# A change to a kernel

A Trainium2 kernel in raw Bass. Each change is traced through the code before it is run; then its result is given, and at the end why.

## The inputs

From the reference program:

~~~python
D_MODEL = 1024
BATCH = 1
SEQ = 256
DEPTH = 2
D_FF = 2816
FFN_HALF = 0.5
DN_HEAD_DIM = 128
DN_HEADS = D_MODEL // 128
DN_WIDTH = DN_HEADS * DN_HEAD_DIM
DN_CONV = 4
DN_CHUNK = 64
SB_HEAD_DIM = 128
SB_HEADS = D_MODEL // 128
SB_WIDTH = SB_HEADS * SB_HEAD_DIM
SB_BLOCK = 128
IN_SIZES = (3 * DN_WIDTH, DN_WIDTH, DN_HEADS, DN_HEADS, SB_WIDTH, SB_WIDTH, SB_WIDTH, D_MODEL, D_MODEL)
N_IN = 4 * DN_WIDTH + 2 * DN_HEADS + 3 * SB_WIDTH + 2 * D_MODEL
RMS_EPS = 1e-6
L2_EPS = 1e-6
HEAD_DIM = 64
MLA_HEADS = 6
MLA_NOPE = 64
MLA_ROPE = 32
MLA_V = 64
MLA_Q_RANK = 256
MLA_KV_RANK = 128
ROPE_THETA = 10000.0
MLA_Q_BLOCK = 128
MOBA_HEADS = 6
MOBA_BLOCK = 256
MOBA_TOPK = 3
MOBA_Q_CHUNK = 32
DIL_PATTERNS = ((128, 1), (512, 4), (2048, 16))
DIL_GROUP_HEADS = 4
DIL_HEADS = DIL_GROUP_HEADS * len(DIL_PATTERNS)
N_ALIBI = DIL_HEADS + MOBA_HEADS
N_BRANCHES = 3
NORM_EPS = 1e-6
NEG_INF = -1e30
MLA_IN = MLA_Q_RANK + MLA_KV_RANK + MLA_ROPE
MLA_OUT = MLA_HEADS * MLA_V
def setup_inputs(seed=0):
    out = dict(first_inputs(seed))
    for name, value in second_inputs(seed + 1).items():
        if name != "x":
            out[name + "_2"] = value
    return out
def setup_inputs(seed=0):
    import zlib
    import numpy as np
    out = dict(_drawn_inputs(seed))
    spreads = {}
    factors = {'ffn1_norm_2': 8.0,
     'mix_norm_2': 8.0,
     'q_norm_2': 8.0,
     'kv_norm_2': 8.0,
     'ffn2_norm_2': 8.0,
     'final_norm_2': 5.171}
    for name, (base, spread) in spreads.items():
        noise = np.random.default_rng([zlib.crc32(name.encode()), seed]).standard_normal(out[name].shape)
        drawn = base * np.exp(spread * noise) if base else spread * noise
        out[name] = jnp.asarray(drawn.astype(out[name].dtype))
    for name, factor in factors.items():
        out[name] = (out[name] * factor).astype(out[name].dtype)
    return out
~~~

## The kernel

This version passes the check below. Parts that the changes do not touch are left out, as marked.

~~~python
from contextlib import ExitStack
import numpy as np
import concourse.bass as bass
from concourse import mybir
F32 = mybir.dt.float32
F32R = mybir.dt.float32r
ACT = mybir.ActivationFunctionType
ALU = mybir.AluOpType
AX = mybir.AxisListType
ds = bass.ds
P = 128
D = 1024
KC = D // P
T = 256
NT = T // P
# ... lines 16 to 24 left out
def const_table():
# ... lines 26 to 48 left out
    tiles = [(0, 0), (1, 0), (1, 1)]
# ... lines 50 to 55 left out
    at, where = 0, {}
# ... lines 57 to 91 left out
        self.base, self.loads, self.items, self.before = base, list(loads), items, before
# ... lines 93 to 120 left out
def build(nc, a, consts_dram, out_dram):
    where = const_table()[1]
    ncol = max(b for _, b in where.values())
    with ExitStack() as ctx:
        top = [(nc.sbuf_base + 63) // 64 * 64]
        def put(name, shape, dt=F32, at=None):
            here = top[0] if at is None else at
            t = nc.alloc_sbuf_tensor_at(name, [P] + shape, dt, offset=here)
            size = 4 * int(np.prod(shape))
            if at is None:
                top[0] = (here + size + 63) // 64 * 64
            assert here + size <= nc.sbuf_usable_end, (name, here + size, nc.sbuf_usable_end)
            return t
# ... lines 134 to 162 left out
        C = {k: consts[:, lo:hi] for k, (lo, hi) in where.items()}
        ident, ones = C["ident"], C["ones"]
        bank = [ctx.enter_context(nc.psum_tensor(f"bank{b}", [P, 512], F32)) for b in range(8)]
# ... lines 166 to 222 left out
        def cols(w, at, n=256):
# ... lines 224 to 231 left out
        def split_hi(act, p, j):
# ... lines 233 to 235 left out
            act.activation(w_hi[slot][:, 0:n], raw[slot][:, 0:n], ACT.Copy).then_inc(s_hi, 1)
# ... lines 237 to 245 left out
        def first_tokens(pe, p, q):
            for t in range(NT):
                for j in range(2):
# ... lines 249 to 251 left out
                    hi, lo = slot_view(w_hi[j], KC, n), slot_view(w_lo[j], KC, n)
# ... lines 253 to 261 left out
        def features(pe, slot, out, in_hi, in_lo, k=KC, n=256, off=0, m=P):
            hi = slot_view(w_hi[slot][:, off:off + k * n], k, n)
            lo = slot_view(w_lo[slot][:, off:off + k * n], k, n)
# ... lines 265 to 269 left out
        def by_tiles(pe, p, j, out, in_hi, in_lo, ready, count):
            slot = j % RING
            pe.wait_ge(s_lo, p.base + (j + 1 + START))
            hi, lo = slot_view(w_hi[slot], KC, 256), slot_view(w_lo[slot], KC, 256)
# ... lines 274 to 280 left out
        def tokens(pe, slot, out, in_hi, in_lo, k=KC, n=256, off=0):
            hi = slot_view(w_hi[slot][:, off:off + k * n], k, n)
            lo = slot_view(w_lo[slot][:, off:off + k * n], k, n)
# ... lines 284 to 301 left out
        def update_dve(dve, q, c, order, done, scale):
# ... lines 303 to 307 left out
            dve.scalar_tensor_tensor(out=x[:, t, half(n)], in0=bank[2 * t + n][:, :], scalar=scale,
                                     in1=x[:, t, half(n)], op0=ALU.mult, op1=ALU.add).then_inc(s_x, 1)
# ... lines 310 to 314 left out
        def gain_dve(dve, q, c, order):
# ... lines 316 to 318 left out
            dve.tensor_tensor(xg[:, c, :], x[:, t, half(n)], gain[:, half(n)], ALU.mult).then_inc(s_xg, 1)
        def low_dve(dve, q, c, order):
            src, hi, lo = turned_x(order, c)
            dve.wait_ge(s_xhi, 4 * q + (c + 1))
            dve.tensor_tensor(lo, src, hi.bitcast(F32), ALU.subtract).then_inc(s_xlo, 1)
        def high_act(act, q, c, order):
            src, hi, _ = turned_x(order, c)
            act.wait_ge(s_xT, 4 * q + (c + 1))
            act.activation(hi, src, ACT.Copy).then_inc(s_xhi, 1)
# ... lines 328 to 356 left out
        def first_ffn_act(act, p):
# ... lines 358 to 360 left out
            act.activation(first_rows(w_hi, 0), first_rows(raw, 0), ACT.Copy).then_inc(s_first_hi, 1)
            high_act(act, 0, 1, BY_HALVES)
            act.wait_ge(loaded[0], p.loaded(0))
            act.activation(first_rows(w_hi, 1), first_rows(raw, 1), ACT.Copy).then_inc(s_hi, 1)
# ... lines 365 to 371 left out
        def first_ffn_dve(dve, p, update):
# ... lines 373 to 390 left out
            dve.reciprocal(rstd[:, :], root[:, :]).then_inc(s_rstd, 1)
# ... lines 392 to 410 left out
        def to_ffn_dve(dve, q, p, update):
# ... lines 412 to 426 left out
            dve.reciprocal(rstd[:, :], root[:, :]).then_inc(s_rstd, 1)
# ... lines 428 to 441 left out
        def vecs_dve(dve):
# ... lines 443 to 449 left out
            dve.tensor_copy(neg_r[:, :], C["sb_neg"]).then_inc(s_masks, 1)
        def chunk_square_act(act, q, c):
            t, n = BY_ROWS[c]
            act.wait_ge(s_x, 4 * q + (c + 1))
            act.activation(squared[:, t, half(n)], x[:, t, half(n)], ACT.Square,
                           accum_out=squares[:, c:c + 1]).then_inc(s_sq, 1)
# ... lines 456 to 475 left out
        def mean_square_dve(dve, q, t):
            dve.wait_ge(s_sq, mixers(q) + (2 * t + 1))
            dve.tensor_scalar(mean_square[:, t:t + 1], squares[:, 2 * t:2 * t + 1], 1.0 / D, EPS, ALU.mult,
                              ALU.add).then_inc(s_base, 1)
        def scaled_gain_dve(dve, q, t):
# ... lines 481 to 485 left out
            for n in range(2):
                dve.scalar_tensor_tensor(out=xg[:, 2 * t + n, :], in0=x[:, t, half(n)], scalar=rstd[:, t:t + 1],
                                         in1=gain[:, half(n)], op0=ALU.mult, op1=ALU.mult).then_inc(s_xg, 1)
# ... lines 489 to 531 left out
        def ffn_pe(pe, p, q, f):
            early = f == 0
            def gate_up(u, h, t, j, slot, first):
# ... lines 535 to 538 left out
                hi, lo = slot_view(w_hi[slot], 4, 512), slot_view(w_lo[slot], 4, 512)
# ... lines 540 to 566 left out
            def down(kk, t, n, slot, par, start, stop):
                hi, lo = slot_view(w_hi[slot], 2, D), slot_view(w_lo[slot], 2, D)
# ... lines 569 to 601 left out
        def ffn_act(act, p, q, f):
# ... lines 603 to 611 left out
            def hi_hidden(u, par):
                act.wait_ge(s_hT, f * UNITS + (u + 1))
                act.activation(hid_hi[par][:, :, :], pair[6 + par], ACT.Copy).then_inc(s_hhi, 1)
            def next_hi(j, slot, n_loaded):
                act.wait_ge(loaded[slot], n_loaded)
                act.wait_ge(s_used, p.freed(j))
                act.activation(w_hi[slot][:, :], raw[slot][:, :], ACT.Copy).then_inc(s_hi, 1)
# ... lines 619 to 639 left out
        def ffn_dve(dve, p, q, f):
            def lo(j, slot):
# ... lines 642 to 644 left out
            def hide(u, t):
                dve.wait_ge(s_gact, (f * UNITS + u) * 2 + (t + 1))
                dve.scalar_tensor_tensor(out=hidden[:, t, :], in0=bank[gate_bank(u) + t][:, 256:512], scalar=rstd[:, t:t + 1],
                                         in1=gate_act[:, t, :], op0=ALU.mult, op1=ALU.mult).then_inc(s_hid[t], 1)
# ... lines 649 to 674 left out
        def out_pe(pe, p, j0, ready, count, sizes):
            first = [sum(sizes[:i]) for i in range(len(sizes))]
            last = len(sizes) - 1
            def part(i, kk, t, n):
                slot = (j0 + i) % RING
                hi, lo = slot_view(w_hi[slot], sizes[i], D), slot_view(w_lo[slot], sizes[i], D)
# ... lines 681 to 838 left out
        def bring_phase(sp, p, parts, before=None):
# ... lines 840 to 1010 left out
        def stick_scores_pe(pe, l, r):
# ... lines 1012 to 1016 left out
            for i in range(2):
# ... lines 1018 to 1023 left out
                pe.matmul(b[:, 256:384], sk_[:, h, P:T], sq_[:, h, P:T], start=False, stop=False,
                          skip_group_check=True).then_inc(s_z, 1)
# ... lines 1026 to 1034 left out
        def stick_out_pe(pe, l, r):
            wait_read(pe, l, SBV[r])
            for i in range(2):
# ... lines 1038 to 1041 left out
                pe.matmul(b[:, 128:256], v[:, 1, :], w[:, 256:384], start=False, stop=True,
                          skip_group_check=True).then_inc(s_pv, 1)
# ... lines 1044 to 1124 left out
        def mixer1_act(act, pm, po, q, l):
# ... lines 1126 to 1135 left out
            for j, (kind, arg) in enumerate(pm.items):
# ... lines 1137 to 1165 left out
                elif kind == "ba":
                    act.activation(ba_rows[0:16, :], b[0:16, 0, :], ACT.Copy).then_inc(s_read, 1)
                elif kind in ("sbq", "sbk"):
# ... lines 1169 to 1173 left out
                    act.activation(sb_root[:, :], sb_ss[:, :], ACT.Sqrt, bias=eps_col[:, 1:2]).then_inc(s_sbroot, 1)
                elif kind == "sbv":
                    i = SBV.index(j)
                    act.activation(sv[:, :, 256 * i:256 * i + 256], b, ACT.Copy).then_inc(s_read, 1)
                elif kind == "gb":
                    i = j - GB0
                    act.activation(gate_b[:, 2 * i:2 * i + 2, :], b, ACT.Copy).then_inc(s_read, 1)
# ... lines 1181 to 1207 left out
        def delta_gates_act(act, l):
# ... lines 1209 to 1216 left out
            act.activation(small["ninv"][:, :, :], small["ssk"][:, :, :], ACT.Ln,
                           bias=eps_col[:, 0:1]).then_inc(s_sm_a, 1)
        def delta_decays_act(act, l):
            act.wait_ge(s_sm_d, l * 3 + 3)
            act.activation(small["egc"][:, :, :], small["gcum"][:, :, :], ACT.Exp)
            act.activation(small["kend"][:, :, :], small["kend"][:, :, :], ACT.Exp).then_inc(s_sm_a, 1)
        def decays_act(act, l, p):
# ... lines 1224 to 1226 left out
            act.activation(De[p % 2][:, :, :], De[p % 2][:, :, :], ACT.Exp).then_inc(s_De, 1)
        def row_decays_act(act, l, G):
# ... lines 1229 to 1231 left out
            act.activation(egb[:, :, :], b4[2], ACT.Exp).then_inc(s_egb, 1)
        def stick_logs_act(act, l, r):
# ... lines 1234 to 1242 left out
            act.activation(both[:, :, :], both[:, :, :], ACT.Ln, bias=eps_col[:, 2:3]).then_inc(s_ln, 1)
        def stick_weights_act(act, l, r):
            for i in range(2):
                act.wait_ge(s_R, l * 8 + (2 * r + i + 1))
                act.activation(sticks[r % 2][:, i, :], stick_bank(r, i)[:, 0:384], ACT.Exp).then_inc(s_w, 1)
        def stick_out_act(act, l, r):
            for i in range(2):
                h = 2 * r + i
                act.wait_ge(s_pv, l * 8 + (h + 1))
                act.activation(ob_hi[:, h, :], stick_bank(r, i)[:, 0:256], ACT.Copy).then_inc(s_obhi, 1)
# ... lines 1253 to 1287 left out
        def out1_act(act, po, l):
            for i in range(4):
                act.wait_ge(s_mg, l * 4 + (i + 1))
                act.activation(xn_hi[:, 2 * i:2 * i + 2, :], gate_b[:, 2 * i:2 * i + 2, :],
                               ACT.Copy).then_inc(s_mhi, 1)
# ... lines 1293 to 1295 left out
        def mixer1_dve(dve, pm, po, q, l):
            dve.wait_ge(s_rest, 16 * n_rest)
            for j, (kind, arg) in enumerate(pm.items):
# ... lines 1299 to 1327 left out
                if kind == "b":
# ... lines 1329 to 1332 left out
                    dve.tensor_tensor(gate_b[:, 2 * i:2 * i + 2, :], pair[j % 2], gate_b[:, 2 * i:2 * i + 2, :],
                                      ALU.mult).then_inc(s_readv, 1)
# ... lines 1335 to 1358 left out
        def kq_sums_dve(dve, l, n):
            dst = small[("ssk", "ssq")[n // 4]][:, :, 2 * (n % 4):2 * (n % 4) + 2]
            dve.wait_ge(s_ksq, l * 8 + (n + 1))
            dve.tensor_reduce(dst, kq_sq[:, :, :].rearrange("p (c h) n -> p c h n", c=NT), AX.X,
                              ALU.add).then_inc(s_kss, 1)
        def delta_gates_dve(dve, l, j):
            ba = bank[6][:, 64:96].rearrange("p (c h) -> p c h", c=2)
            if j == 6:
                dve.wait_ge(s_bat, l + 1)
                dve.tensor_scalar(small["u"][:, :, 0:HEADS], ba[:, :, 0:HEADS], -1.0, None, ALU.mult)
                dve.tensor_tensor(small["u"][:, :, HEADS:2 * HEADS], ba[:, :, HEADS:2 * HEADS],
                                  dta[:, 0, l:l + 1, :].to_broadcast([P, 2, HEADS]), ALU.add).then_inc(s_sm_d, 1)
            if j == 8:
# ... lines 1372 to 1375 left out
                dve.scalar_tensor_tensor(out=small["graw"][:, :, :], in0=small["softp"][:, :, HEADS:2 * HEADS],
                                         scalar=-1.0, in1=small["alog_e"][:, 0:1, :].to_broadcast([P, 2, HEADS]),
                                         op0=ALU.mult, op1=ALU.mult).then_inc(s_sm_d, 1)
# ... lines 1379 to 1415 left out
        def sb_sums_dve(dve, l, n):
            dve.wait_ge(s_sbsq, l * 8 + (n + 1))
            dve.tensor_reduce(sb_ss[:, :], sb_sq[:, :, :], AX.X, ALU.add).then_inc(s_sbss, 1)
        def sb_scale_dve(dve, l, j, n):
# ... lines 1420 to 1424 left out
            dve.tensor_tensor(sb_tok[n % 2][:, :, :].rearrange("p t (h n) -> p (t h) n", h=2), b4[j % 2],
                              bc(sb_rn[:, :], P), ALU.mult).then_inc(s_readv, 1)
        def sb_ready_dve(dve, l, n):
# ... lines 1428 to 1431 left out
            dve.tensor_scalar(dst, pair[5], vecs[0][:, l, col:col + 1], float(P) ** 0.5 if is_k else 1.0, ALU.mult,
                              ALU.mult).then_inc(s_sbr, 1)
        def stick_softplus_dve(dve, l, r):
            dve.wait_ge(s_ln, l * 4 + (r + 1))
            for i in range(2):
                w = sticks[r % 2][:, i, :]
                dve.scalar_tensor_tensor(out=w, in0=stick_bank(r, i)[:, 0:384], scalar=0.0, in1=w,
                                         op0=ALU.max, op1=ALU.add).then_inc(s_sp, 1)
# ... lines 1440 to 1445 left out
        def delta_dve(dve, l, step):
            def wait_pe(n):
                dve.wait_ge(s_dnp, l * 10 + n)
            if step == 1:
# ... lines 1450 to 1453 left out
                dve.tensor_scalar(Ui[64:96, :, :, 96:128], out[64:96], -1.0, None, ALU.mult).then_inc(s_dnd, 1)
            if step == 2:
                wait_pe(K0T)
                for i in range(2):
                    ins = dve.tensor_tensor(kT[:, 4 * i:4 * i + 4, tok(0)], b4[(2, 5)[i]],
                                            bc(small["kend"][:, 0, 4 * i:4 * i + 4], P), ALU.mult)
                ins.then_inc(s_dnd, 1)
            if step == 3:
                wait_pe(L6B)
                for c in range(NT):
                    ins = dve.tensor_scalar(Ui[0:64, c, :, 64:128], small_blocks(3 + c, 64)[0:64, 0], -1.0, None,
                                            ALU.mult)
                ins.then_inc(s_dnd, 1)
            if step == 6:
                wait_pe(KS)
                for h in range(HEADS):
                    r1 = vT[:, h, tok(1)]
                    ins = dve.scalar_tensor_tensor(out=r1, in0=b4[(3, 4)[h // 4]][:, h % 4, :],
                                                   scalar=small["negc"][:, 1, h:h + 1], in1=r1,
                                                   op0=ALU.mult, op1=ALU.add)
                ins.then_inc(s_dnd, 1)
            if step == 8:
                dve.wait_ge(s_osq, l * 4 + 4)
                dve.tensor_scalar(small["rso"][:, :, :], small["ssq"][:, :, :], P * EPS, P * EPS * EPS, ALU.mult, ALU.add)
                for c in range(NT):
                    dve.tensor_reduce(small["sso"][:, c, :], o_sq[c][:, :, :], AX.X, ALU.add)
                dve.drain()
                dve.scalar_tensor_tensor(out=small["rso"][:, :, :], in0=small["sso"][:, :, :], scalar=1.0 / P,
                                         in1=small["rso"][:, :, :], op0=ALU.mult, op1=ALU.add).then_inc(s_oss, 1)
            if step == 9:
                dve.wait_ge(s_oroot, l + 1)
                dve.reciprocal(small["rso"][:, :, :], small["sso"][:, :, :])
                dve.drain()
                wait_read(dve, l, Z[3])
                for g in range(2):
                    for h in range(4 * g, 4 * g + 4):
                        for c in range(NT):
                            o = b4[((2, 5), (3, 4))[c][h // 4]][:, h % 4, :]
                            z = (zs_first if h < 4 else zs)[:, c, P * h:P * h + P]
                            ins = dve.scalar_tensor_tensor(out=z, in0=o, scalar=small["rso"][:, c, h:h + 1], in1=z,
                                                           op0=ALU.mult, op1=ALU.mult)
                    ins.then_inc(s_on, 1)
            if step == 11:
                out_gain = vecs[0][:, l, V_DN_OUT:V_DN_OUT + 1]
                for i in range(4):
                    dve.wait_ge(s_oat, l * 2 + (i // 2 + 1))
                    src, s = pair[(6, 7, 2, 3)[i]], slice(2 * i, 2 * i + 2)
                    dve.tensor_scalar(oa_hi[:, s, :], src, out_gain, None, ALU.mult)
                    dve.drain()
                    dve.scalar_tensor_tensor(out=oa_lo[:, s, :], in0=src, scalar=out_gain,
                                             in1=oa_hi[:, s, :].bitcast(F32), op0=ALU.mult,
                                             op1=ALU.subtract).then_inc(s_oalo, 1)
        def out1_dve(dve, pm, po, l):
            split_lo(dve, po, 2)
            for i in range(4):
                s = slice(2 * i, 2 * i + 2)
# ... lines 1510 to 1514 left out
                dve.tensor_tensor(gate_a[:, s, :], pair[4 + i], gate_a[:, s, :], ALU.mult)
                dve.drain()
                dve.tensor_tensor(gate_b[:, s, :], gate_a[:, s, :], gate_b[:, s, :], ALU.add).then_inc(s_mg, 1)
# ... lines 1518 to 1526 left out
        def mixer1_pool(pool, l):
            for p in range(4):
# ... lines 1529 to 1532 left out
                pool.tensor_tensor(gt[p % 2][:, :, :], over(C["triu"], 4),
                                   bc(small["graw"][:, c, 4 * G:4 * G + 4], P), ALU.mult).then_inc(s_gt, 1)
            for G in range(2):
# ... lines 1536 to 1538 left out
                pool.tensor_tensor(qd, qd, egb[:, :, :], ALU.mult).then_inc(s_qd, 1)
            solve_pool(pool, l)
        def solve_pool(pool, l):
# ... lines 1542 to 1548 left out
            for j in range(31):
# ... lines 1550 to 1552 left out
                pool.tensor_tensor(t, Ed[0:n, j, j + 1:32].unsqueeze(2).to_broadcast([n, m, k]),
                                   Xd[0:n, j, 0:k].unsqueeze(1).to_broadcast([n, m, k]), ALU.mult)
# ... lines 1555 to 1564 left out
        v2 = put("values2", [NT, 24 * 64], at=shared + 24576)
        mob = put("moba_qk", [6, T], at=shared + 36864)
        dil = put("dil_qk", [12, T], at=shared + 43008)
        qm = put("mla_q", [6, T], at=shared + 55296)
        km = put("mla_k", [6, T], at=shared + 61440)
        o_mob = [put(f"o_mob{i}", [3, T], F32R, at=shared + 67584 + 3072 * i) for i in range(2)]
        o_mla = [put(f"o_mla{i}", [3, T], F32R, at=shared + 73728 + 3072 * i) for i in range(2)]
        o_dil = [put(f"o_dil{i}", [2, T], F32R, at=shared + 36864 + 2048 * i) for i in range(2)]
        turned = put("turned", [2, T], at=shared + 40960)
        S = put("scores", [3, 384], at=shared + 79872)
# ... lines 1575 to 1583 stand in the diff
        linv = put("latent_inv", [2, T], at=shared + 63488)
        c_hi = put("latent_hi", [3, T], F32R, at=shared + 73728)
        c_lo = put("latent_lo", [3, T], F32R, at=shared + 76800)
        merged2 = put("merged2", [KC, T], at=shared + 43008)
# ... lines 1588 to 1592 left out
        s_lroot = sem("latent_root")
# ... lines 1594 to 1599 left out
        s_rope = sem("rope_done")
        s_A = sem("unit_scores")
        s_B = sem("unit_max")
        s_C = sem("unit_exp")
        s_D = sem("unit_probs")
        s_E = sem("unit_transposed")
        s_F = sem("unit_copied")
        s_E8 = sem("ninth_tile_transposed")
        s_F8 = sem("ninth_tile_copied")
        s_G = sem("unit_out")
        s_H = sem("unit_out_hi")
        s_L = sem("unit_out_lo")
# ... lines 1612 to 1615 left out
        KINDS2 = [k for k, _ in MIX2]
        MOB0, CKV, DIL0, UQ, UKV, GATE0 = (KINDS2.index(k) for k in ("mob", "ckv", "dil", "uq", "kv", "gate"))
        DV = [j for j, k in enumerate(KINDS2) if k == "dv"]
# ... lines 1619 to 1621 left out
        def wait_bank2(pe, l, j):
            former = max(i for i in range(j) if bank2(i) == bank2(j) and i not in (UQ, UKV))
            pe.wait_ge(s2_read, l * READ2 + sum(1 for i in range(former + 1) if i not in (UQ, UKV)))
        def turned_tile(k):
            at = P * (k % 4) if k < 8 else 3 * P
            return bank[(6, 2, 5)[k // 4]][:, at:at + P]
        BR_BANKS = ((4, 5, 6), (7, 0, 1), (2, 3, 4), (5, 6, 7))
        def unit_plan():
# ... lines 1630 to 1639 stand in the diff
                    h = 4 * g + i
                    lo = 64 * (h % 2)
                    heads.append((dil[lo:lo + 64, h // 2, :], dil[lo:lo + 64, 6 + h // 2, :], 768 + 64 * h, table,
                                  slopes[h]))
# ... lines 1644 to 1649 stand in the diff
            bring_gain(sp, pm, a["mix_norm_2"][l])
            if l == 0:
                sp.wait_ge(s_on, 2 * LAYERS)
                sp.dma_start(consts[:, where["causal"][0]:ncol], consts_dram[:, where["causal"][0]:ncol]
# ... lines 1654 to 1661 left out
            def way_out(kind, at, slot):
                v = slot_view(slot, KC, 256)
                if kind in ("out", "out_half"):
                    return out_rows(a["w_out_2"][l], slot, at, 2 if kind == "out" else 1)
                return [(v[:, 0:3, :], cols(a["w_br_mla_2"][l], at)), (v[:, 3:6, :], cols(a["w_br_moba_2"][l], at)),
# ... lines 1667 to 1677 stand in the diff
                pe.matmul(bank[3 + b][:, 0:P], q[:, 0:P], k[:, 0:P], start=True, stop=True)
                mm = pe.matmul(bank[3 + b][:, P:384], q[:, P:T], k[:, 0:T], start=True, stop=True)
# ... lines 1680 to 1699 stand in the diff
                pe.matmul(bank[7][lo:lo + 64, 0:T], v2[:, 0, v:v + 64], PT[:, b, 0:T], start=(b == 0), stop=False,
                          skip_group_check=True)
# ... lines 1702 to 1717 stand in the diff
                act.activation(flat[:, 1024:1152], turned_tile(8), ACT.Copy).then_inc(s_F8, 1)
                act.wait_ge(s_E, l * 16 + (n + 1))
                act.activation(flat[:, 0:512], bank[6][:, :], ACT.Copy)
                act.activation(flat[:, 512:1024], bank[2][:, :], ACT.Copy).then_inc(s_F, 1)
        def out_hi_act(act, l, n):
            act.wait_ge(s_G, l * 16 + (n + 1))
            act.activation(units[n][2][0][:, units[n][3], :], bank[7][:, 0:T], ACT.Copy).then_inc(s_H, 1)
        def out_lo_dve(dve, l, n):
            hi, lo = units[n][2]
            i = units[n][3]
            dve.wait_ge(s_H, l * 8 + (n // 2 + 1))
# ... lines 1729 to 1752 stand in the diff
                if j < 2:
                    continue
                slot = j % RING
                pe.wait_ge(s_lo, pm.base + (j + 1 + START))
# ... lines 1757 to 1764 left out
                for half in range(2):
                    mm = project2(pe, kind, slot, bank2(j), half)
                    if half == 1:
                        mm.then_inc(s_used, 1)
# ... lines 1769 to 1774 stand in the diff
                    scores_pe(pe, l, n)
                if j == CKV + 2:
                    pe.wait_ge(s_lsq, l + 1)
                    pe.matmul(bank[5][:, 0:T], ones, lsq[:, 0, :], start=True, stop=False)
                    pe.matmul(bank[5][:, 0:T], ones, lsq[:, 1, :], start=False, stop=True)
                    pe.matmul(bank[5][:, T:2 * T], ones, lsq[:, 2, :], start=True, stop=True).then_inc(s_lss, 1)
                if j == UKV + 1:
                    turn = C["turn"][0:96, :]
                    pe.wait_ge(s_upr, l * 8 + 8)
                    pe.matmul(bank[3][0:96, 0:T], turn, kr[0:96, :], start=True, stop=True).then_inc(s_turn, 1)
                    for i in range(3):
                        pe.matmul(bank[TURN_BANK[1 + i]][0:96, :], turn, qm[0:96, 2 * i:2 * i + 2, :], start=True,
                                  stop=True).then_inc(s_turn, 1)
            return out2_pe(pe, po, l)
        def project2(pe, kind, slot, b, half):
            n = 128 if kind == "mv2" else 256
            hi, lo = slot_view(w_hi[slot], KC, n), slot_view(w_lo[slot], KC, n)
            out = pair[b][:, half, 0:n] if kind in ("mv", "mv2", "dv") else pair[b][:, half, :]
            for kc in range(KC):
                if kind in ("mv", "mv2", "dv"):
                    tk = slice(P * half, P * half + P)
                    mm = product(pe, out, xn_hi[:, kc, tk], xn_lo[:, kc, tk], hi[:, kc, :], lo[:, kc, :],
                                 kc == 0, kc == KC - 1)
                else:
                    at = 64 if kind == "ckv" and half else P * half
                    mm = product(pe, out, hi[:, kc, at:at + P], lo[:, kc, at:at + P], xn_hi[:, kc, :],
# ... lines 1801 to 1813 left out
        def up_kv_pe(pe, l):
            slot = UKV % RING
            for i in range(3):
                if i == 1:
                    pe.wait_ge(s_L, l * 8 + 3)
# ... lines 1819 to 1825 left out
            for t in range(NT):
                pe.wait_ge(s_upr, l * 8 + (t + 2))
                w = [x_[slot][:, 0:768].rearrange("p (h n) -> p h n", h=6)[:, :, 64:128] for x_ in (w_hi, w_lo)]
                tk = slice(P * t, P * t + P)
                mm = product(pe, bank[4 + t][:, 0:384].rearrange("p (h n) -> p h n", h=6), c_hi[:, 2, tk],
                             c_lo[:, 2, tk], w[0], w[1], True, True)
                mm.then_inc(s_used if t else s_up, 1)
# ... lines 1833 to 1838 stand in the diff
                            act.wait_ge(s_up, l * 6 + (i + 1))
                        else:
                            act.wait_ge(s_used, pm.base + (j + 1 + START))
                        act.activation(qm[:, 2 * i:2 * i + 2, :], pair[UP_BANK[i]], ACT.Copy).then_inc(s_upr, 1)
                elif kind == "kv":
                    for i in range(3):
                        act.wait_ge(s_up, l * 6 + (i + 3))
                        act.activation(km[:, 2 * i:2 * i + 2, :], pair[UP_BANK[3 + i]], ACT.Copy).then_inc(s_upr, 1)
                    for t in range(NT):
# ... lines 1848 to 1851 left out
                        act.activation(v2[:, t, 0:384], bank[4 + t][:, 0:384], ACT.Copy).then_inc(s_upr, 1)
                else:
                    act.wait_ge(s_used, pm.base + (j + 1 + START))
                    if kind == "cq":
                        act.activation(latent[:, 0:2, :], b, ACT.Copy)
                        ins = act.activation(lsq[:, 0:2, :], b, ACT.Square)
                    elif kind == "ckv":
                        act.activation(latent[:, 2, :], b[:, 0, :], ACT.Copy)
                        act.activation(lsq[:, 2, :], b[:, 0, :], ACT.Square).then_inc(s_lsq, 1)
                        ins = act.activation(kr[:, :], b[:, 1, :], ACT.Copy)
                    elif kind == "mob":
                        for c in range(2):
                            t = 2 * (j - MOB0) + c
                            ins = act.activation(mob[:, t, :], b[:, c, :], ACT.Copy, scale=0.125 if t < 3 else 1.0)
                    elif kind == "dil":
                        t = 2 * (j - DIL0)
                        ins = act.activation(dil[:, t:t + 2, :], b, ACT.Copy, scale=0.125 if t < 6 else 1.0)
                    elif kind in ("mv", "mv2", "dv"):
                        n = 128 if kind == "mv2" else 256
                        at = {"mv": 384, "mv2": 640}[kind] if kind != "dv" else 768 + 256 * DV.index(j)
                        ins = act.activation(v2[:, :, at:at + n], b[:, :, 0:n], ACT.Copy)
                    else:
# ... lines 1874 to 1879 stand in the diff
                for n in unit_at(j - 1):
                    copy_act(act, l, n)
                for n in unit_at(j):
                    exp_act(act, l, n)
# ... lines 1884 to 1887 left out
                if j == CKV + 2:
                    act.wait_ge(s_lss, l + 1)
                    act.activation(lroot[:, 0, :], bank[5][:, 0:T], ACT.Sqrt, bias=eps_col[:, 3:4], scale=96.0 / 256)
                    act.activation(lroot[:, 1, :], bank[5][:, T:2 * T], ACT.Sqrt, bias=eps_col[:, 0:1],
                                   scale=1.0 / P).then_inc(s_lroot, 1)
                if j == CKV + 4:
                    act.wait_ge(s_lat, l + 1)
                    act.activation(c_hi[:, :, :], latent[:, :, :], ACT.Copy).then_inc(s_lhi, 1)
                if j >= N2 - 3:
                    sigmoid_act(act, j - (N2 - 3))
# ... lines 1898 to 1909 stand in the diff
                if j + 3 < N2:
                    split_lo(dve, pm, j + 3)
                else:
                    split_lo(dve, po, j + 3 - N2)
                if j in (UKV + 1, UKV + 2):
                    rope_dve(dve, l, j - UKV + 1)
                if j == CKV + 2:
                    dve.wait_ge(s_lroot, l + 1)
                    dve.reciprocal(linv[:, :, :], lroot[:, :, :])
                    dve.drain()
                    for i in range(3):
                        ins = dve.scalar_tensor_tensor(out=latent[:, i, :], in0=latent[:, i, :],
                                                       scalar=vecs[1][:, l, V_QN + i:V_QN + i + 1], in1=linv[:, i // 2, :],
                                                       op0=ALU.mult, op1=ALU.mult)
# ... lines 1924 to 1930 left out
        def rope_dve(dve, l, i):
            dve.wait_ge(s_turn, l * 4 + (i + 1))
            m = 1 if i == 0 else 2
            t = kr[0:96, :].unsqueeze(1) if i == 0 else qm[0:96, 2 * i - 2:2 * i, :]
            src = pair[TURN_BANK[i]][0:96, 0:m, :]
            dve.tensor_tensor(turned[0:96, 0:m, :], src, over(C["sin"], m)[0:96], ALU.mult)
            dve.tensor_tensor(t, t, over(C["cos"], m)[0:96], ALU.mult)
            dve.drain()
            ins = dve.tensor_tensor(t, t, turned[0:96, 0:m, :], ALU.add)
            dve.drain()
            if i == 0:
                ins = dve.tensor_copy(km[64:96, :, :], kr[64:96, :].unsqueeze(1).to_broadcast([32, 6, T]))
            ins.then_inc(s_rope, 1)
        def out2_pe(pe, po, l):
            outs = ((o_mla, 0, 3), (o_mob, 3, 3), (o_dil, 6, 2))
            for j in range(4):
# ... lines 1947 to 1949 left out
                if j == 0:
                    pe.wait_ge(s_L, l * 8 + 8)
                if j == 1:
                    pe.wait_ge(s2_read, l * READ2 + READ2)
                for b, ((hi, lo), k0, k) in enumerate(outs):
                    mm = features(pe, j % RING, pair[BR_BANKS[j][b]], hi, lo, k=k, off=256 * k0)
# ... lines 1956 to 1962 left out
        def out2_act(act, po, l):
            sigmoid_act(act, 3)
            for j in range(6):
                split_hi(act, po, j + 3)
                if j < 4:
                    s = slice(2 * j, 2 * j + 2)
                    act.wait_ge(s2_mg, l * 4 + (j + 1))
                    act.activation(xn_hi[:, s, :], merged2[:, s, :], ACT.Copy).then_inc(s2_mhi, 1)
        def out2_dve(dve, po, l):
            for j in range(4):
                s = slice(2 * j, 2 * j + 2)
# ... lines 1974 to 1976 left out
                for i in range(3):
                    dve.tensor_tensor(p[i][:, :, :], pair[BR_BANKS[j][i]],
                                      gates2[:, KC * i + 2 * j:KC * i + 2 * j + 2, :], ALU.mult)
                dve.drain()
                dve.tensor_tensor(p[0][:, :, :], p[0][:, :, :], p[1][:, :, :], ALU.add)
                dve.drain()
                dve.tensor_tensor(merged2[:, s, :], p[0][:, :, :], p[2][:, :, :], ALU.add).then_inc(s2_mg, 1)
# ... lines 1984 to 1993 left out
        mixer_sp.append(mixer2_sp)
        mixer_pe.append(mixer2_pe)
        mixer_act.append(mixer2_act)
        mixer_dve.append(mixer2_dve)
# ... lines 1998 to 2029 left out
        def _(sp):
# ... lines 2031 to 2044 left out
        def _(pe):
# ... lines 2046 to 2061 left out
        def _(act):
# ... lines 2063 to 2076 left out
            def scaled_act(t):
                act.wait_ge(s_xg, 4 * last_norm + (2 * t + 1))
                act.wait_ge(s_rstd, LAYERS * 2 * 2 + t + 1)
                act.activation(xg[:, 2 * t, :], xg[:, 2 * t, :], ACT.Copy, scale=rstd[:, t:t + 1]).then_inc(s_yact, 1)
# ... lines 2081 to 2092 left out
        def _(dve):
# ... lines 2094 to 2113 left out
            def scaled_dve(t):
                dve.wait_ge(s_root, roots(last_norm) + (t + 1))
                dve.reciprocal(rstd[:, t:t + 1], root[:, t:t + 1]).then_inc(s_rstd, 1)
                dve.drain()
                dve.tensor_scalar(xg[:, 2 * t + 1, :], xg[:, 2 * t + 1, :], rstd[:, t:t + 1], None,
                                  ALU.mult).then_inc(s_y, 1)
# ... lines 2120 to 2132 left out
        def _(pool):
# ... lines 2134 to 2147 left out
~~~

## The check

Each version is built for the chip and then run in the instruction-level simulator with its race detector on. The run must end, and the outputs must be finite and agree with the reference within bounds. A version can fail by a data race, a semaphore race, a deadlock, NaN or inf, wrong values, a read of memory that it has not written, or a refusal by the build. The simulator fills memory that was never written with NaN and refuses most reads of bytes that still belong to an earlier tile. The race detector takes semaphore waits and drains, with what follows from them, as order. Queue order serves between TensorE's matmuls and transposes, except in the row-tile case below; on another engine it does not order a compute instruction's write after an earlier compute instruction's read, whatever the distance. It also counts as data races, when nothing orders them, two engines on one PSUM bank and 32-partition quadrant, reads included; two matmuls from different row tiles of one tiling mode into one bank and quadrant; and two Pool instructions in which different Q7 cores both read or both write the same 16 partitions, the cores being counted from each operand's start partition. A wait on an engine's compute instruction covers its earlier compute instructions. Most reads of SBUF or PSUM bytes last written under another tensor's name are refused, padding included.

## Change 1, to the kernel above

~~~diff
--- before.py
+++ after.py
@@ -1575,9 +1575,9 @@
         PT = put("probs_t", [3, 384], at=shared + 84480)
         kr = put("mla_k_rope", [T], at=shared + 89088)
         stat_at = shared + 90112
-        nmax = put("neg_max", [2], at=stat_at)
-        den = put("denominator", [2], at=stat_at + 64)
-        rden = put("reciprocal", [2], at=stat_at + 128)
+        nmax = put("neg_max", [4], at=stat_at)
+        den = put("denominator", [4], at=stat_at + 64)
+        rden = put("reciprocal", [4], at=stat_at + 128)
         latent = put("latent", [3, T], at=shared + 55296)
         lsq = put("latent_sq", [3, T], at=shared + 58368)
         lroot = put("latent_root", [2, T], at=shared + 61440)
@@ -1630,10 +1630,10 @@
             units = []
             for h in range(6):
                 lo = 64 * (h % 2)
-                units.append((6 + h, [(mob[lo:lo + 64, h // 2, :], mob[lo:lo + 64, 3 + h // 2, :], 384 + 64 * h,
+                units.append((None, [(mob[lo:lo + 64, h // 2, :], mob[lo:lo + 64, 3 + h // 2, :], 384 + 64 * h,
                                        "all", slopes[12 + h])], o_mob, h // 2))
             for h in range(6):
-                units.append((UKV + 2 + h, [(qm[0:96, h, :], km[0:96, h, :], 64 * h, "causal", 1.0)], o_mla, h // 2))
+                units.append((None, [(qm[0:96, h, :], km[0:96, h, :], 64 * h, "causal", 1.0)], o_mla, h // 2))
             for i in range(4):
                 heads = []
                 for g, table in enumerate(("window", "step4", "step16")):
@@ -1644,6 +1644,9 @@
                 units.append((UKV + 8 + i, heads, o_dil, i // 2))
             return units
         units = unit_plan()
+        PAIR_ITEMS = (6, 8, 10, UKV + 2, UKV + 4, UKV + 6)
+        def pair_at(j):
+            return [p for p, i in enumerate(PAIR_ITEMS) if i == j]
         def unit_at(j):
             return [n for n, u in enumerate(units) if u[0] == j]
         def mixer2_sp(sp, pm, po, l):
@@ -1667,11 +1670,39 @@
                         (v[:, 6:8, :], cols(a["w_br_dil_2"][l], at))]
             bring_phase(sp, pm, proj)
             bring_phase(sp, po, way_out)
+        def pair_scores_pe(pe, l, p):
+            pe.wait_ge(s_B, l * 16 + 2 * p)
+            if p >= 3:
+                pe.wait_ge(s_rope, l * 4 + p - 1)
+            heads = [units[2 * p + e][1][0] for e in range(2)]
+            for e, (q, k, _, _, _) in enumerate(heads):
+                pe.matmul(bank[3 + e][:, 0:P], q[:, 0:P], k[:, 0:P], start=True, stop=True)
+            for e, (q, k, _, _, _) in enumerate(heads):
+                pe.matmul(bank[3 + e][:, P:384], q[:, P:T], k[:, 0:T], start=True, stop=True).then_inc(s_A, 1)
+        PAIR_T = (6, 5)
+        def pair_transposes_pe(pe, l, p):
+            if p == 1:
+                pe.wait_ge(s_lroot, l + 1)
+            for e in range(2):
+                pe.wait_ge(s_D, l * 16 + (2 * p + e + 1))
+                for i in range(3):
+                    mm = pe.transpose(bank[PAIR_T[e]][:, P * i:P * i + P], S[:, e, P * i:P * i + P], ident)
+                mm.then_inc(s_E, 1)
+        def pair_values_pe(pe, l, p):
+            if p:
+                pe.wait_ge(s_L, l * 8 + p)
+            if p == 3:
+                pe.wait_ge(s_rope, l * 4 + 4)
+            pe.wait_ge(s_F, l * 16 + (2 * p + 2))
+            v = [units[2 * p + e][1][0][2] for e in range(2)]
+            for e in range(2):
+                pe.matmul(bank[7][64 * e:64 * e + 64, 0:T], v2[:, 0, v[e]:v[e] + 64], PT[:, e, 0:T], start=True,
+                          stop=False, skip_group_check=True)
+            for e in range(2):
+                pe.matmul(bank[7][64 * e:64 * e + 64, P:T], v2[:, 1, v[e]:v[e] + 64], PT[:, e, T:384], start=False,
+                          stop=True, skip_group_check=True).then_inc(s_G, 1)
         def scores_pe(pe, l, n):
-            if n:
-                pe.wait_ge(s_B, l * 16 + n)
-            if n in (6, 8):
-                pe.wait_ge(s_rope, l * 4 + (2 if n == 6 else 4))
+            pe.wait_ge(s_B, l * 16 + n)
             for b, (q, k, _, _, _) in enumerate(units[n][1]):
                 if b == 2 and n > 12:
                     pe.wait_ge(s_F8, l * 4 + (n - 12))
@@ -1680,20 +1711,15 @@
             mm.then_inc(s_A, 1)
         def transposes_pe(pe, l, n):
             pe.wait_ge(s_D, l * 16 + (n + 1))
-            tiles = range(3 * len(units[n][1]))
-            if n >= 12:
-                pe.transpose(turned_tile(8), S[:, 2, 2 * P:3 * P], ident).then_inc(s_E8, 1)
-                tiles = range(8)
-            for k in tiles:
+            pe.transpose(turned_tile(8), S[:, 2, 2 * P:3 * P], ident).then_inc(s_E8, 1)
+            for k in range(8):
                 mm = pe.transpose(turned_tile(k), S[:, k // 3, P * (k % 3):P * (k % 3) + P], ident)
             mm.then_inc(s_E, 1)
         def values_pe(pe, l, n):
             _, heads, _, _ = units[n]
             lo = 64 * (n % 2)
-            if n >= 2 and n % 2 == 0:
+            if n % 2 == 0:
                 pe.wait_ge(s_L, l * 8 + n // 2)
-            if n == 6:
-                pe.wait_ge(s_rope, l * 4 + 4)
             pe.wait_ge(s_F, l * 16 + (n + 1))
             for b, (_, _, v, _, _) in enumerate(heads):
                 last = b == len(heads) - 1
@@ -1702,16 +1728,21 @@
                 mm = pe.matmul(bank[7][lo:lo + 64, P:T], v2[:, 1, v:v + 64], PT[:, b, T:384], start=False, stop=last,
                                skip_group_check=True)
             mm.then_inc(s_G, 1)
+        def scores_of(n):
+            return S[:, n % 2:n % 2 + 1, :] if n < 12 else S[:, :, :]
+        def stat(t, n, c):
+            at = 2 * (n % 2) + c if n < 12 else c
+            return t[:, at:at + 1]
         def exp_act(act, l, n):
-            k = len(units[n][1])
             act.wait_ge(s_B, l * 16 + (n + 1))
-            act.activation(S[:, 0:k, 0:P], S[:, 0:k, 0:P], ACT.Exp, bias=nmax[:, 0:1], accum_out=den[:, 0:1])
-            act.activation(S[:, 0:k, P:384], S[:, 0:k, P:384], ACT.Exp, bias=nmax[:, 1:2],
-                           accum_out=den[:, 1:2]).then_inc(s_C, 1)
+            for c, cut in enumerate((slice(0, P), slice(P, 384))):
+                part_ = scores_of(n)[:, :, cut]
+                ins = act.activation(part_, part_, ACT.Exp, bias=stat(nmax, n, c), accum_out=stat(den, n, c))
+            ins.then_inc(s_C, 1)
         def copy_act(act, l, n):
             if n < 12:
                 act.wait_ge(s_E, l * 16 + (n + 1))
-                act.activation(PT[:, 0, :], bank[6][:, 0:384], ACT.Copy).then_inc(s_F, 1)
+                act.activation(PT[:, n % 2, :], bank[PAIR_T[n % 2]][:, 0:384], ACT.Copy).then_inc(s_F, 1)
             else:
                 flat = PT[:, :, :].rearrange("p b n -> p (b n)")
                 act.wait_ge(s_E8, l * 4 + (n - 11))
@@ -1729,24 +1760,28 @@
             dve.tensor_tensor(lo[:, i, :], bank[7][:, 0:T], hi[:, i, :].bitcast(F32), ALU.subtract).then_inc(s_L, 1)
         def max_dve(dve, l, n):
             heads = units[n][1]
-            k = len(heads)
             dve.wait_ge(s_dist, 16)
             dve.wait_ge(s_A, l * 16 + (n + 1))
+            b0 = n % 2 if n < 12 else 0
             for b, (_, _, _, table, slope) in enumerate(heads):
-                dve.scalar_tensor_tensor(out=S[:, b, :], in0=C[table], scalar=float(slope), in1=bank[3 + b][:, 0:384],
-                                         op0=ALU.mult, op1=ALU.add)
+                dve.scalar_tensor_tensor(out=S[:, b0 + b, :], in0=C[table], scalar=float(slope),
+                                         in1=bank[3 + b0 + b][:, 0:384], op0=ALU.mult, op1=ALU.add)
             dve.drain()
-            axis = AX.X if k == 1 else AX.XY
-            cut = (lambda s: S[:, 0, s]) if k == 1 else (lambda s: S[:, 0:k, s])
-            dve.tensor_reduce(nmax[:, 0:1], cut(slice(0, P)), axis, ALU.max, negate=True)
-            dve.tensor_reduce(nmax[:, 1:2], cut(slice(P, 384)), axis, ALU.max, negate=True).then_inc(s_B, 1)
+            for c, cut in enumerate((slice(0, P), slice(P, 384))):
+                if n < 12:
+                    ins = dve.tensor_reduce(stat(nmax, n, c), S[:, b0, cut], AX.X, ALU.max, negate=True)
+                else:
+                    ins = dve.tensor_reduce(stat(nmax, n, c), S[:, :, cut], AX.XY, ALU.max, negate=True)
+            ins.then_inc(s_B, 1)
         def probs_dve(dve, l, n):
-            k = len(units[n][1])
             dve.wait_ge(s_C, l * 16 + (n + 1))
-            dve.reciprocal(rden[:, :], den[:, :])
+            at = slice(2 * (n % 2), 2 * (n % 2) + 2) if n < 12 else slice(0, 2)
+            dve.reciprocal(rden[:, at], den[:, at])
             dve.drain()
-            dve.tensor_scalar(S[:, 0:k, 0:P], S[:, 0:k, 0:P], rden[:, 0:1], None, ALU.mult)
-            dve.tensor_scalar(S[:, 0:k, P:384], S[:, 0:k, P:384], rden[:, 1:2], None, ALU.mult).then_inc(s_D, 1)
+            for c, cut in enumerate((slice(0, P), slice(P, 384))):
+                part_ = S[:, n % 2, cut] if n < 12 else S[:, :, cut]
+                ins = dve.tensor_scalar(part_, part_, stat(rden, n, c), None, ALU.mult)
+            ins.then_inc(s_D, 1)
         def mixer2_pe(pe, pm, po, q, l):
             first_tokens(pe, pm, q)
             for j, (kind, _) in enumerate(MIX2):
@@ -1769,6 +1804,12 @@
                     if half == 0:
                         for n in unit_at(j - 2):
                             values_pe(pe, l, n)
+                        for p in pair_at(j - 2):
+                            pair_transposes_pe(pe, l, p)
+                for p in pair_at(j - 2):
+                    pair_values_pe(pe, l, p)
+                for p in pair_at(j):
+                    pair_scores_pe(pe, l, p)
                 for n in unit_at(j - 1):
                     transposes_pe(pe, l, n)
                 for n in unit_at(j):
@@ -1833,6 +1874,9 @@
         def mixer2_act(act, pm, po, q, l):
             for j, (kind, _) in enumerate(MIX2):
                 b = pair[bank2(j)]
+                for p in pair_at(j - 2):
+                    for e in range(2):
+                        copy_act(act, l, 2 * p + e)
                 if kind == "uq":
                     for i in range(3):
                         if i < 2:
@@ -1874,6 +1918,11 @@
                         t = 2 * (j - GATE0)
                         ins = act.activation(gates2[:, t:t + 2, :], b, ACT.Copy)
                     ins.then_inc(s2_read, 1)
+                for p in pair_at(j - 2):
+                    out_hi_act(act, l, 2 * p + 1)
+                for p in pair_at(j):
+                    for e in range(2):
+                        exp_act(act, l, 2 * p + e)
                 for n in unit_at(j - 2):
                     if n % 2:
                         out_hi_act(act, l, n)
@@ -1898,12 +1947,19 @@
             out2_act(act, po, l)
         def mixer2_dve(dve, pm, po, q, l):
             for j, (kind, _) in enumerate(MIX2):
+                for p in pair_at(j - 2):
+                    out_lo_dve(dve, l, 2 * p + 1)
                 for n in unit_at(j - 2):
                     if n % 2:
                         out_lo_dve(dve, l, n)
                 if j == UKV + 1:
                     for i in range(2):
                         rope_dve(dve, l, i)
+                for p in pair_at(j):
+                    for e in range(2):
+                        max_dve(dve, l, 2 * p + e)
+                    for e in range(2):
+                        probs_dve(dve, l, 2 * p + e)
                 for n in unit_at(j):
                     max_dve(dve, l, n)
                     probs_dve(dve, l, n)
~~~

### Trace

1. Hunks, in order.
   - `nmax`, `den`, `rden` grow from 2 to 4 columns, at offsets 0, 64 and 128 of `stat_at`.
   - Units 0..11 get item `None`. `PAIR_ITEMS` and `pair_at` are new.
   - New `pair_scores_pe` (banks 3 and 4, `s_A`), `pair_transposes_pe` (banks 6 and 5, `s_E`), `pair_values_pe` (bank 7 halves, `s_G`).
   - `scores_pe`, `transposes_pe`, `values_pe` now serve only n >= 12.
   - `scores_of`, `stat`, `exp_act`, `copy_act`, `max_dve`, `probs_dve` select by n % 2.
   - The PE, ACT and DVE item loops call the pair functions.

2. Space and shapes. Four floats are 16 bytes, below the 64-byte spacing. `S` spans 79872 to 84480 and `PT` 84480 to 89088, neither resized. `scores_of(0)` is [P,1,384], cut to [P,1,128] for both input and output. `S[:, b0, cut]` is 2-D with AX.X. `stat` gives `[P,1]` columns 0..3. Each DVE op has at most one PSUM input (`bank[3 + b0 + b]`, table in SBUF). The shapes are legal.

3. PE order at pair 0 to pair 1 (items 6, 8, 10). Item 6: `wait_ge(s_B, 0)`, then four matmuls, leaving `s_A`=2. Item 8: after half 0, `s_D` >= 1, three transposes to bank 6, `s_E`=1; `s_D` >= 2, three to bank 5, `s_E`=2; values wait `s_F` >= 2, `s_G`=2; pair 1 scores wait `s_B` >= 2, `s_A`=4.
   Does `max_dve(2)` overwrite `S[:,0]` while pair 0 is still being transposed? It waits `s_A` >= 3, incremented by a matmul queued after those transposes. The Trainium skill's TensorE page says matmuls start and complete in program order, so the wait covers them.

4. Banks 3 and 4. With mob operands, e=0 uses rows 0..63 and e=1 rows 64..127: different row tiles. One bank with two row tiles would collide, but the outputs are `bank[3 + e]`, two banks. `s_A` for e=0 fires after bank 3's last write; DVE then reads bank 3 while PE finishes bank 4. Reuse by pair p+1 waits `s_B` >= 2p+2, after both maxima. Both halves of a bank use start=True, and nothing accumulates across them.

5. Bank 7. e=0 writes partitions 0..63, e=1 64..127. The PSUM page of the Trainium skill has the first matmul clear bits only on the bank and quadrants written, so the second start leaves quadrants 0 and 1 alone. The second matmul at P:T accumulates onto set bits. `PT` tiles are (q0,k0), (q1,k0), (q1,k1); columns 0:256 pair with `v2[:,0]` and 256:384 with `v2[:,1]`. Values are right.
   Reuse: `s_L` >= p for p >= 1. `out_lo_dve(2p+1)` waits `s_H` >= p+1, and ACT increments `s_H` once per pair. Counts agree through p=5; unit 12 waits `s_L` >= 6.

6. Bank 5 against the latent sums. `lss` matmuls at CKV+2 write bank 5. Pair 0's ACT copy of bank 5 precedes `pair_values_pe(0)` through `s_F` >= 2, so a sum later on PE is safe. Pair 1's transposes wait `s_lroot` >= l+1, incremented after ACT reads both halves. MIX2 is unprinted. This needs CKV+2 to be 8 or 9; with three mob items, two value items and cq ahead of ckv, CKV=6 fits. At item 8 the order on PE is values, pair 1 scores, sums; on ACT copy, evacuation, out_hi, exps, root. No cycle results.

7. ACT and DVE buffers. `PT[:, e]` is rewritten after `s_E` of the pair, behind the previous values on PE. `nmax` is rewritten by DVE after it waited `s_C` in the previous `probs_dve`. `den` is rewritten by ACT after `s_B` of the new pair, behind the old reciprocal and its drain. For `rden`, e=0 writes columns 0:2 and e=1 2:4; the next pair is separated from the old reads by the drain in `max_dve`. The DVE rewrite of `S[:, e]` follows PE, which had waited `s_D`.

8. Deadlock at item 8. DVE starts with `out_lo_dve(1)`, waiting `s_H`; ACT needs `s_E` (PE after half 0), `s_used` (half 1) and `s_G`. PE needs `s_D` from item 6 and `s_lo` for item 8, produced at item 5. Then DVE's maxima need PE scores, ACT's exps need maxima, probs need exps. It flows. Before the change, values for units 0..5 ran in the projection loop at items 8..13, so item 12, where pair 2 is transposed, is a projection item.

9. Up-projection. `up_kv_pe` waits `s_L` >= l*8+3, and PE has already waited `s_D` and `s_F` for pair 2, so banks 3 to 6 are free.

10. Rope, pair 3 at UKV+2. The wait is `s_rope` >= 2. DVE runs ropes 0 and 1, then 2 at UKV+1, and 3 after the pair at UKV+2. Heads 0 and 1 need ropes 0 and 1: met. Pair 4 waits 3, pair 5 waits 4: met.
    Does writing bank 4 meet rope 2 still reading it? `TURN_BANK` is left out. Bank 3 is rope 0. The removed n == 6 wait for rope 4 before bank 7 implies rope 3 uses bank 7. If bank 4 belongs to rope 1, the wait covers it; if to rope 2, this is a race. No printed line shows the latter. Bank 5 at UKV+4 comes after `s_D` >= 7, which follows rope 2 in DVE order. The rope 4 wait moved into `pair_values_pe(3)`.

11. Handover to unit 12 at UKV+8. Pair 5 is transposed and valued there; `s_F` >= 12 frees banks 6 and 5. `scores_pe(12)` waits `s_B` >= 12 and writes banks 3, 4, 5. `max_dve(12)` waits `s_A` >= 13, behind the transposes that read `S`. `s_E8`, `s_F8` and `s_G` counts continue from 12. Layer 1 starts at 16 for each.

12. Weighing. No fault follows from the printed lines. The riskiest access is pair 3's score write to bank 4, closed by `pe.wait_ge(s_rope, l * 4 + p - 1)` if rope 1 holds that bank; next is bank 5, closed by the `s_lroot` wait. A pass is the forecast, with a bank race as the remaining risk.

Verdict before the run: it passes the check (chance of passing: 80 in 100).

### Result

The version passed the check. It also gave the right result on a Trainium2 chip.

## Why change 1 passed

A near version failed with a data race:

~~~text
PsumBankConflict: PSUM bank conflict (core 0): PE WRITE(bank5) and the earlier Activation READ(bank5) both use PSUM bank 5, partitions 0-31, and nothing orders them: the earlier instruction is Activation instruction #830 and engine PE is only synchronized with Activation instructions through #827.
Prior Instruction I-16387 : ACT Activation out=[dt.float32@latent_root_165_set+256:[[512, 128], [1, 256]]] in=[dt.float32@bank5_set+256:[[512, 128], [1, 256]], dt.float32@eps_col_58_set:[[4, 128], [1, 1]], 0.0078125, 0] func=ActivationFunctionType.Sqrt  update:S[latent_root]++1
[cut]
~~~

From that version to this one:

~~~diff
--- before.py
+++ after.py
@@ -1682,4 +1682,6 @@
         PAIR_T = (6, 5)
         def pair_transposes_pe(pe, l, p):
+            if p == 1:
+                pe.wait_ge(s_lroot, l + 1)
             for e in range(2):
                 pe.wait_ge(s_D, l * 16 + (2 * p + e + 1))
~~~

The easiest place to break is bank 5, which serves both the latent sums and the new `PAIR_T = (6, 5)` transposes. At `j == CKV + 2`, PE writes the sums and ACT reads them in two `ACT.Sqrt` activations. ACT issues these after pair 1's `exp_act` calls, if that item is 8 or 9 (MIX2 is left out). At item 10, pair 1's transpose with e=1 writes bank 5. Its wait on `s_D` reaches back through `probs_dve` and `s_C` only to those exps.

The near version's message fits: the earlier access is the Sqrt reading `bank5_set+256`, Activation instruction #830, while PE is synchronized only through #827. The message does not name the PE instruction. The added wait stands at the head of pair 1's transposes and removed the race, and the first write to bank 5 after it is the e=1 transpose. The only differing lines are `if p == 1:` and `pe.wait_ge(s_lroot, l + 1)`. `s_lroot` is incremented by that second Sqrt, so the wait covers both reads.

The wait cannot deadlock if the sums stand at item 8 or 9, since PE issues them before item 10. The deciding rule, that two engines on one bank and quadrant need an order, comes from the check and the message. The Trainium skill's PSUM page agrees and makes it a hardware error. The passing version was right on the chip; the near one was not run there.

The trace in hindsight. The forecast was right. Step 6 decided it: it paired the `lss` matmuls in bank 5 with pair 1's transposes and closed the hazard with the `s_lroot` wait. Step 11 is false on one count: `s_E8` and `s_F8` do not continue from 12, nor does layer 1 start at 16 for them. Their waits are `l * 4 + (n - 11)` and `l * 4 + (n - 12)`, so they count only units 12 to 15, four per layer, and the change leaves them as they were; the slip does not touch the verdict. Step 6 placed CKV at 6 without MIX2; the near message supports sums later on ACT than the exps of item 8. Step 10 inferred the banks in `TURN_BANK` from a removed wait, a guess about left-out lines; the pass shows that the race feared on bank 4 was not reported, and so settles that doubt for the checker. Step 8 treated item 12 as a projection item by inference, which a run that ends supports.

To carry over. When a change gives a PSUM bank a second use, find every other engine's reads of that bank and check that the new writer's waits reach past the last one. A wait through another chain may stop at earlier instructions on the reader's queue.
